# A change to a kernel

A Trainium2 kernel in raw Bass. Each change is traced through the code before it is run; then its result is given, and at the end why.

## The inputs

From the reference program:

~~~python
D_MODEL = 2048
BATCH = 1
SEQ = 256
DEPTH = 1
N_MEM = 256
BRANCH_W = 1024
N_BRANCH = 3
CHUNK = 128
SG_GROUPS = 8
SG_GROUP_W = BRANCH_W // SG_GROUPS
SSM_GROUP_W = 16
SSM_GROUPS = BRANCH_W // SSM_GROUP_W
SSM_STATE = 64
XA_HEADS = 4
XA_HEAD_DIM = BRANCH_W // XA_HEADS
N_IN = 7 * BRANCH_W + N_BRANCH * D_MODEL
EPS = 1e-6
DT_MIN = 1e-3
DT_MAX = 1e-1
EIG_CLIP = 1e-4
N_MIXERS = 2
GRID_W = 64
N_HEADS = 16
HEAD_DIM = D_MODEL // N_HEADS
WIN_H_MAX = 8
WIN_W = 16
CONV_WIDTH = 31
D_FF = 4 * D_MODEL
N_CONV_LAYERS = (DEPTH + N_MIXERS - 1) // N_MIXERS
N_NA_LAYERS = DEPTH // N_MIXERS
NORM_EPS = 1e-5
_drawn_inputs = setup_inputs
def setup_inputs(seed=0):
    out = dict(first_inputs(seed))
    for name, value in second_inputs(seed + 1).items():
        if name != "x":
            out[name + "_2"] = value
    return out
def setup_inputs(seed=0):
    import zlib
    import numpy as np
    out = dict(_drawn_inputs(seed))
    spreads = {}
    factors = {'mem_norm_g': 8.0,
     'sg_ln_g': 18.998,
     'sg_ln_b': 64.0,
     'ssm_a_re': 64.0,
     'ssm_a_im': 27.88,
     'ssm_log_dt': 28.112,
     'ssm_b_re': 38.296,
     'ssm_b_im': 38.296,
     'ssm_c_re': 37.992,
     'ssm_c_im': 38.536,
     'glu_w': 16.614,
     'glu_b': 64.0,
     'norm_mix_g_2': 6.061,
     'norm_ffn_g_2': 3.997,
     'final_norm_g_2': 7.809,
     'conv_b_pw1_2': 6.134,
     'conv_b_dw_2': 10.161,
     'conv_ln_g_2': 5.571,
     'conv_ln_b_2': 6.591,
     'conv_b_pw2_2': 4.078,
     'sg_b': 3.342}
    for name, (base, spread) in spreads.items():
        noise = np.random.default_rng([zlib.crc32(name.encode()), seed]).standard_normal(out[name].shape)
        drawn = base * np.exp(spread * noise) if base else spread * noise
        out[name] = __import__('jax').numpy.asarray(drawn.astype(out[name].dtype))
    for name, factor in factors.items():
        out[name] = (out[name] * factor).astype(out[name].dtype)
    return out
~~~

## The kernel

This version passes the check below. Parts that the changes do not touch are left out, as marked.

~~~python
import math
from contextlib import ExitStack
import numpy as np
import concourse.bass as bass
from concourse import mybir
F32 = mybir.dt.float32
F32R = mybir.dt.float32r
I32 = mybir.dt.int32
ALU = mybir.AluOpType
ACT = mybir.ActivationFunctionType
AX = mybir.AxisListType.X
T = 256
RAW, WN = 7, 4
CH = 1024
MAGIC = 12582912.0
C_OFF = {}
_n = 0
for _name, _w in (("pre", 16), ("memg", 16), ("post", 16), ("glub", 8), ("d", 8), ("mix", 16), ("ffn", 16),
                  ("fin", 16), ("bpw1", 32), ("bdw", 16), ("lng", 16), ("lnb", 16), ("bpw2", 16),
                  ("glng", 8), ("glnb", 8), ("wdw", 496), ("are", 32), ("aim", 32), ("ldt", 32), ("iota", 16)):
    C_OFF[_name] = (_n, _w)
    _n += _w
NCONST = _n
class Job:
    def __init__(self, stage, t, kind, name, idx, nch):
        self.stage, self.t, self.kind, self.name, self.idx, self.nch = stage, t, kind, name, idx, nch
        self.banks, self.before, self.members = [], [], ()
        self.end = self.half = self.comb = self.evac = self.col = self.grp = 0
        self.tells = False
# ... lines 30 to 86 left out
    def one(stage, t, kind, name, idx, nch):
        group(Job(stage, t, kind, name, idx, nch))
# ... lines 89 to 141 left out
ON_PE = (4, 7, 10, 13, 14, 15)
ON_DVE = [t for t in range(16) if t not in ON_PE]
STEP, JOBS = plan()
NC = len(STEP)
ENDED = {}
# ... lines 147 to 149 left out
AT = {(j.stage, j.t): j for j in JOBS}
def end(stage, t):
    return AT[stage, t].end
def first(stage, t=0):
    return next(c for c in range(NC) if STEP[c][0] is AT[stage, t])
P1, P1_END = first("p1g"), end("cv", 15)
def ended(c, stage):
    return next((j for j in ENDED.get(c, ()) if j.stage == stage), None)
PLAIN = {c for c in range(NC) if STEP[c][0].kind == "C"}
ON_POOL = {c for c in range(4, 32, 2)} | (set(range(P1, P1_END + 12)) - set(range(P1_END, P1_END + 3)) -
                                             PLAIN)
LOW_V, LOW_G, HIGH = {}, {}, {}
# ... lines 162 to 165 left out
RX = 5
MEM_SQ, MEM_R = 17, 23
MEM_N = 26
S5_SET, S5_SIN, S5_STEP = 50, 67, 5
BIAS = 36
S5 = 81
Q_ORDER = (3, 0, 1, 2)
LN_V, Z = 48, 55
ATT = 112
GELU, GELU_STEP = 168, 11
class Waits:
    def __init__(self, e):
        self.e, self.seen, self.n = e, {}, 0
    def wait_ge(self, sem, v):
        if self.seen.get(id(sem), 0) < v:
            self.e.wait_ge(sem, v)
            self.seen[id(sem)] = v
    def own(self):
        self.n += 1
        return 1
class HiLo:
    def __init__(self, both, n):
        self.hi, self.lo = both[:, 0:n, :], both[:, n:2 * n, :]
        self.both = both.rearrange("p (h n) t -> p h n t", h=2)
# ... lines 190 to 225 left out
TAPS = taps_plan()
PIVOT, NEXT = end("gt", 8) + 2, end("gt", 12) + 2
OUT, FFN = first("out"), first("up")
CENTRED = ((0, 4), (4, 4), (8, 4), (12, 1), (13, 2), (15, 1))
NORMED = ((0, 1), (1, 1)) + tuple((t, 2) for t in range(2, 16, 2))
NORMED_FOR = [next(n + 1 for n, (t, nt) in enumerate(NORMED) if t <= k < t + nt) for k in range(16)]
POST = end("out", 15)
HIGH_POST = range(POST + 3, POST + 11)
LN2 = P1_END
LAST_PAD = end("gt", 15)
HIGH_LN = range(LN2 + 4, LN2 + 10)
def hybrid(nc, a, out):
    with ExitStack() as ctx:
        _build(nc, a, out, ctx)
def _build(nc, a, out, ctx):
    def sem(name):
        return ctx.enter_context(nc.semaphore(name))
    ctx.enter_context(nc.sbuf_tensor("arena", [128, 212800 // 4], F32))
    base = 16512
    def at(name, off, n, dt=F32):
        return nc.alloc_sbuf_tensor_at(name, [128, n], dt, offset=base + off)[:, :]
    K1 = 1024
# ... lines 248 to 250 left out
    o_YX = o_YA + 16 * K1
    o_YB = o_YX + 16 * K1
    o_X = o_YB + 16 * K1
    o_M = o_X + 16 * K1
    o_F = o_M + 16 * K1
# ... lines 256 to 259 left out
    def tiles(name, off, n, dt=F32):
        return at(name, off, n * T, dt).rearrange("p (n t) -> p n t", t=T)
    def pair2(name, off):
        return at(name, off, 512).rearrange("p (r t) -> p r t", r=2)
    Hr = tiles("Hr", o_H, 32, F32R)
# ... lines 265 to 277 left out
    uT = tiles("uT", o_F + 8 * K1, 8)
    Bs = at("Bs", o_F + 16 * K1, 2048).rearrange("p (r t n) -> p r t n", r=2, t=8)
    Cs = at("Cs", o_F + 24 * K1, 2048).rearrange("p (r k n) -> p r k n", r=2, k=32)
    tab = at("tab", o_F + 32 * K1, 2048).rearrange("p (s w k n) -> p s w k n", s=2, w=2, k=32)
    sq0 = tiles("sq0", o_YB, 16)
    ang = at("ang", o_YB, 1024)
    angt = at("angt", o_YB + 4 * K1, 1024)
    ct = at("ct", o_YB + 8 * K1, 2048).rearrange("p (r k n) -> p r k n", r=2, k=32)
    sv = at("sv", o + 4 * K1, 512).rearrange("p (i n) -> p i n", n=32)
    wcs = [pair2(f"wcs{i}", o_YB + 2 * i * K1) for i in range(2)]
    wsc = pair2("wsc", o_YB + 4 * K1)
    wpt = pair2("wpt", o_YB + 6 * K1)
    wm1 = pair2("wm1", o_YB + 8 * K1)
    wm2 = pair2("wm2", o_YB + 10 * K1)
    wn = [pair2(f"wn{i}", o_YB + (12 + 2 * i) * K1) for i in range(2)]
    wn_early = [pair2(f"wnE{i}", o_YX + (12 + 2 * i) * K1) for i in range(2)]
    wn_late = [pair2(f"wnL{i}", o_X + (12 + 2 * i) * K1) for i in range(2)]
    sgw = at("sgw", o_F, 1024).rearrange("p (g t) -> p g t", g=8)
    sgb = at("sgb", o_F + 4 * K1, 1024).rearrange("p (g t) -> p g t", g=8)
    qT = tiles("qT", o_X, 8)
    KT = tiles("KT", o_X + 8 * K1, 8)
    vn = at("vn", o_M, 2048).rearrange("p (c n) -> p c n", c=2)
    zb = tiles("zb", o_M + 8 * K1, 8)
    pT = at("pT", o_YX, 512).rearrange("p (m t) -> p m t", m=2)
    F0 = tiles("F0", o_F, 16)
    upad = [at(f"upad{i}", o_F + 28 * K1 + i * 1152, 286) for i in range(4)]
    F1 = tiles("F1", o_YB, 16)
    fold = [tiles(f"fold{i}", o_F + (8 + 4 * i) * K1, 4) for i in range(2)]
    wide = [at(f"wide{i}", o_F + i * 1152, 288) for i in range(6)]
# ... lines 307 to 312 left out
    bank = [ctx.enter_context(nc.psum_tensor(f"bank{i}", [128, 512], F32))[:, :] for i in range(8)]
# ... lines 314 to 327 left out
    hb = small[:, 16:32]
    r_mem, r_x = Pb
    st = small[:, 32:64]
    mA = keep[0]
    def cv(name, i=0):
        off = C_OFF[name][0] + i
        return cst[:, off:off + 1]
    def cvs(name):
        off, width = C_OFF[name]
        return cst[:, off:off + width]
    rr = cvs("ldt")
    def states(tt, q):
        return wn[q] if q < 2 else (wn_early if tt < 4 else wn_late)[q - 2]
    S5_BANK = (3, 4, 5, 6)
    def row(ap):
        return ap.rearrange("p (o t) -> p o t", o=1)
    s_raw = [sem(f"s_raw{i}") for i in range(RAW)]
    s_cst0, s_cst, s_bc, s_sg, s_out = sem("s_cst0"), sem("s_cst"), sem("s_bc"), sem("s_sg"), sem("s_out")
    s_x = [sem(f"s_x{i}") for i in range(4)]
    s_mem = [sem(f"s_mem{i}") for i in range(4)]
    s_xa = [sem(f"s_xagain{i}") for i in range(4)]
    s_v, s_a, s_p = sem("s_v"), sem("s_a"), sem("s_p")
    s_hi, s_low_v, s_low_g, s_mm = sem("s_hi"), sem("s_low_v"), sem("s_low_g"), sem("s_mm")
    s_half, s_comb, s_evac = sem("s_half"), sem("s_comb"), sem("s_evac")
    s_sum, s_mean, s_eps, s_root, s_rstd = sem("s_sum"), sem("s_mean"), sem("s_eps"), sem("s_root"), sem("s_rstd")
    s_ones, s_id = sem("s_ones"), sem("s_id")
    s_x0h, s_x0l, s_xq = sem("s_x0h"), sem("s_x0l"), sem("s_xq")
    s_xn, s_hh, s_hl = sem("s_xn"), sem("s_hh"), sem("s_hl")
    s_mq, s_mn, s_mh, s_ml = sem("s_mq"), sem("s_mn"), sem("s_mh"), sem("s_ml")
    s_u = sem("s_u")
    s_ang, s_sin, s_s5 = sem("s_ang"), sem("s_sin"), sem("s_s5")
    s_tab, s_bu, s_m, s_n, s_n4, s_cy, s_s5y = (sem("s_tab"), sem("s_bu"), sem("s_m"), sem("s_n"), sem("s_n4"),
                                               sem("s_cy"), sem("s_s5y"))
    s_gq, s_gpoly, s_gth, s_gy, s_gph, s_gpl = (sem("s_gq"), sem("s_gpoly"), sem("s_gth"), sem("s_gy"),
                                                sem("s_gph"), sem("s_gpl"))
    s_glb, s_glt, s_glu = sem("s_glb"), sem("s_glt"), sem("s_glu")
    s_tril, s_wsum, s_bias = sem("s_tril"), sem("s_wsum"), sem("s_bias")
    s_vmean, s_vc, s_vsq, s_veps, s_vroot, s_vrstd, s_vn = (sem("s_vmean"), sem("s_vc"), sem("s_vsq"), sem("s_veps"),
                                                            sem("s_vroot"), sem("s_vrstd"), sem("s_vn"))
    s_zmm, s_z, s_zu = sem("s_zmm"), sem("s_z"), sem("s_zu")
    s_sil, s_gm, s_gh, s_gl = sem("s_sil"), sem("s_gm"), sem("s_gh"), sem("s_gl")
    s_gate, s_mg, s_mgh, s_mgl = sem("s_gate"), sem("s_mg"), sem("s_mgh"), sem("s_mgl")
    s_sc, s_max, s_exp, s_soft, s_tr, s_pt, s_pv, s_o = (sem("s_sc"), sem("s_max"), sem("s_exp"), sem("s_soft"),
                                                         sem("s_tr"), sem("s_pt"), sem("s_pv"), sem("s_o"))
    s_psq, s_f0, s_fsq, s_xsq = sem("s_psq"), sem("s_f0"), sem("s_fsq"), sem("s_xsq")
# ... lines 373 to 385 left out
    def kept(j):
        return None if j.kind == "C" else {"au": scr[2 * j.t % 4], "ag": scr[(2 * j.t + 1) % 4], "g0": scr[j.t % 4], "xg": scr[j.t % 4],
                "g2": scr[j.t % 2], "b2": scr[2 + j.t % 2], "g1": Xf[:, j.t % 16, :], "glu": scr[j.t % 4],
                "bg": scr[j.t % 4], "b1": scr[j.t % 4], "bx": uT[:, j.t % 8, :], "q": qT[:, j.t % 8, :],
                "k": KT[:, j.t % 8, :], "b0": Mf[:, j.t % 16, :], "out": scrB[j.t % 2], "a": scrB[2 * j.t % 8],
                "gt": scrB[(2 * j.t + 1) % 8], "up": scrB[j.t % 8]}[j.stage]
    def done(w, j):
        if j.grp:
            w.wait_ge(s_grp, j.grp)
        else:
            w.wait_ge(s_mm, j.end)
    def of(j):
        return bank[j.banks[0]][:, j.col:j.col + T]
    def slot(t):
        return bank[4 + t % 2][:, 0:T]
    def conv_done(w, ts):
        w.wait_ge(s_conv, sum(t <= max(ts) for t in ON_DVE))
        for t in ON_PE:
            if t in ts:
                w.wait_ge(s_evac, AT["cv", t].evac)
    def sync(e):
        w = Waits(e)
        def chunk(c):
            j, i = STEP[c]
            e.dma_start(raw[:, c % RAW, :], a[j.name][j.idx, i, :, :]).then_inc(s_raw[c % RAW], 16)
        def shift(t):
            i = ON_PE.index(t)
            w.wait_ge(s_pad, t + 1)
            e.dma_start(a["padded"][i, :, :], wide[i]).then_inc(s_away, 16)
            w.wait_ge(s_away, 16 * (i + 1))
            for r in range(4):
                e.dma_start(shifted[i][32 * r:32 * r + 32, :, :], a["padded"][i, :, :].rearrange(
                    "(g c) x -> c g x", g=4)[:, :, r:r + 284]).then_inc(s_shift[i % 3], 16)
# ... lines 419 to 429 left out
        for c in range(1, NC + 1):
# ... lines 431 to 443 left out
            if c in (10, 14):
                e.dma_start(Cs[:, c // 4 - 2, :, :], a["CT"][:, c // 4 - 2, :, :]).then_inc(s_bc, 16)
            if c == 16:
                e.dma_start(sgw[:, :, :], a["sgw"]).then_inc(s_sg, 16)
# ... lines 448 to 457 left out
    def gpsimd(e):
        w = Waits(e)
        def low(c):
            if c not in ON_POOL:
                return
            w.wait_ge(s_hi, HIGH[c])
            if c >= P1 + 3:
                w.wait_ge(s_rstd, 4)
            if c >= P1_END + 3:
                w.wait_ge(s_wide, 3)
            e.tensor_tensor(wl[:, c % RAW, :], raw[:, c % RAW, :], wh[:, c % WN, :].bitcast(F32),
                            ALU.subtract).then_inc(s_low_g, 1)
        def tables(n):
            k = n // 4 * 4 + Q_ORDER[n % 4]
            cs = wcs[n % 2]
            d, p = (x.rearrange("p r (a b) -> p r a b", a=16) for x in (cs, wpt))
            def sides(r, j):
                return (tab[:, 0, r, k, :][:, :, None].broadcast_to((128, 16, 16)),
                        tab[:, 1, j, k, :][:, None, :].broadcast_to((128, 16, 16)))
            w.wait_ge(s_s5, 1)
            if n >= 2:
                w.wait_ge(s_n, n - 1)
            e.tensor_tensor(d[:, 0, :, :], *sides(0, 0), ALU.mult)
            e.tensor_tensor(d[:, 1, :, :], *sides(1, 0), ALU.mult).then_inc(s_p, w.own())
            if n >= 1:
                w.wait_ge(s_tab, n)
            e.tensor_tensor(p[:, 0, :, :], *sides(0, 1), ALU.mult)
            e.tensor_tensor(p[:, 1, :, :], *sides(1, 1), ALU.mult).then_inc(s_p, w.own())
            w.wait_ge(s_p, w.n)
            e.tensor_tensor(cs[:, 0, :], cs[:, 0, :], wpt[:, 1, :], ALU.subtract)
            e.tensor_tensor(cs[:, 1, :], cs[:, 1, :], wpt[:, 0, :], ALU.add).then_inc(s_tab, 1)
        e.memset(ident, 0.0).then_inc(s_p, w.own())
        w.wait_ge(s_p, w.n)
        e.affine_select(out=ident, in_=ident, compare_op=ALU.not_equal, fill=1.0, base=0, pattern=[[-1, 128]],
                        channel_multiplier=1).then_inc(s_id, 1)
        for c in range(1, NC):
# ... lines 494 to 499 left out
            if c == OUT:
                w.wait_ge(s_tab, 32)
                e.memset(unit, 1.0).then_inc(s_unit, 1)
            if c == P1 + 10:
# ... lines 504 to 510 left out
    def scalar(e):
        w = Waits(e)
        def high(c):
            if c in PLAIN:
                return
            w.wait_ge(s_raw[c % RAW], 16 * (c // RAW + 1))
            if c >= WN:
                w.wait_ge(s_mm, c - WN + 1)
            e.activation(wh[:, c % WN, :], raw[:, c % RAW, :], ACT.Copy).then_inc(s_hi, 1)
        def root(n, dst):
            w.wait_ge(s_eps, n)
            e.activation(dst, dst, ACT.Sqrt).then_inc(s_root, 1)
        def half(j, dst, **kw):
            w.wait_ge(s_mm, j.end)
            e.activation(dst, bank[j.banks[0]][:, T:2 * T], ACT.Copy, **kw).then_inc(s_half, 1)
        def gated(j, n, pair, **kw):
            s = kept(j)
            w.wait_ge(s_comb, j.comb)
            e.activation(s, s, ACT.Silu).then_inc(s_sil, 1)
            w.wait_ge(s_gm, n + 1)
            e.activation(pair.hi[:, j.t, :], s, ACT.Copy, **kw).then_inc(s_gh, 1)
        def evac(j):
# ... lines 533 to 561 left out
            elif j.stage in ("g0", "g2", "g1"):
# ... lines 563 to 570 left out
                else:
                    w.wait_ge(s_gm, 16)
                    w.wait_ge(s_o, 8)
                    if t >= 12:
                        w.wait_ge(s_cy, 8)
                half(j, kept(j))
                w.wait_ge(s_comb, j.comb)
# ... lines 578 to 580 left out
                half(j, Mf[:, t, :])
            elif j.stage == "b2":
                w.wait_ge(s_gl, 16)
                if t >= 2:
                    w.wait_ge(s_mg, 16 + t - 1)
                half(j, kept(j))
            elif j.stage == "xg":
                w.wait_ge(s_mg, 16)
                if t >= 4:
                    w.wait_ge(s_gl, 8 + t - 3)
                half(j, kept(j))
                w.wait_ge(s_o, 8)
                gated(j, 8 + t, yx)
            elif j.stage == "glu":
                w.wait_ge(s_mg, 32)
                if t >= 4:
                    w.wait_ge(s_glu, t - 3)
                half(j, kept(j))
                w.wait_ge(s_glb, t + 1)
                e.activation(kept(j), kept(j), ACT.Tanh).then_inc(s_glt, 1)
            elif j.stage == "bg":
                w.wait_ge(s_glu, 8)
                if t >= 4:
                    w.wait_ge(s_gl, 16 + t - 3)
                half(j, kept(j))
                w.wait_ge(s_cy, 8)
                gated(j, 16 + t, yb, scale=0.25)
            elif j.stage == "b1":
# ... lines 609 to 612 left out
            elif j.stage == "out":
                if t == 0:
                    e.preload_act_table(ACT.Sqrt)
                w.wait_ge(s_gm, 24)
                w.wait_ge(s_cy, 8)
                w.wait_ge(s_o, 8)
                if t >= 2:
# ... lines 620 to 668 left out
        def softmax(c):
            h, i = divmod(c - ATT, 12)
            n, s = 2 * h + i // 5, i // 5
            if i < 10 and i % 5 == 1:
                w.wait_ge(s_max, n + 1)
                w.wait_ge(s_s5, 1)
                e.activation(Pb[s], bank[7][:, 0:T], ACT.Exp, bias=stat[:, 4 * s:4 * s + 1],
                             accum_out=stat[:, 4 * s + 1:4 * s + 2]).then_inc(s_exp, 1)
            elif i < 10 and i % 5 == 4:
                w.wait_ge(s_tr, n + 1)
                w.wait_ge(s_mm, end("v", 1))
                e.activation(pT[:, :, s * 128:s * 128 + 128], bank[7][:, 256:512].rearrange("p (m t) -> p m t", m=2),
                             ACT.Copy).then_inc(s_pt, 1)
            elif i >= 10:
                n = 2 * h + i - 10
                w.wait_ge(s_pv, n + 1)
                e.activation(qT[:, n, :], bank[7][:, 0:T], ACT.Copy).then_inc(s_o, 1)
        def norm_v(c):
# ... lines 687 to 702 left out
        def gelu(c):
            t, i = divmod(c - GELU, GELU_STEP)
            s = Pb[t % 2]
            if i == 0:
                w.wait_ge(s_s5y, t + 1)
                w.wait_ge(s_tr, 8)
                if t >= 2:
                    w.wait_ge(s_gy, t - 1)
                e.activation(s, uT[:, t, :], ACT.Square).then_inc(s_gq, 1)
            elif i == 2:
                w.wait_ge(s_gpoly, t + 1)
                e.activation(s, s, ACT.Tanh, scale=math.sqrt(2 / math.pi)).then_inc(s_gth, 1)
            elif i == 4:
                w.wait_ge(s_gy, t + 1)
                w.wait_ge(s_mm, end("b0", 15))
                e.activation(gp.hi[:, t, :], uT[:, t, :], ACT.Copy, scale=0.5).then_inc(s_gph, 1)
        def out_first(t):
            j = AT["out", t]
            w.wait_ge(s_comb, j.comb)
            if t >= 2:
                w.wait_ge(s_psum, t - 1)
            e.activation(scrB[2 + t % 2], kept(j), ACT.Square).then_inc(s_psq, 1)
            e.activation(F0[:, t, :], kept(j), ACT.Copy, scale=cv("post", t)).then_inc(s_f0, 1)
        def out_second(t):
            w.wait_ge(s_f0, t + 1)
            if t >= 2:
                w.wait_ge(s_fsum, t - 1)
            e.activation(scrB[4 + t % 2], F0[:, t, :], ACT.Square).then_inc(s_fsq, 1)
# ... lines 731 to 747 left out
        def conv_squares(n):
            t0, nt = CENTRED[n]
            w.wait_ge(s_ctr, n + 1)
            e.activation(F1[:, t0:t0 + nt, :], Mf[:, t0:t0 + nt, :], ACT.Square).then_inc(s_lsq, 1)
        def norm_conv():
            conv_squares(5)
            w.wait_ge(s_lneps, 1)
            e.activation(st[:, 10:12], st[:, 10:12], ACT.Sqrt).then_inc(s_lnroot, 1)
            e.preload_act_table(ACT.Silu)
            for n, (t0, nt) in enumerate(NORMED):
# ... lines 758 to 851 left out
    def vector(e):
        w = Waits(e)
        def low(c):
            if c in ON_POOL or c in PLAIN:
                return
            w.wait_ge(s_hi, HIGH[c])
            e.tensor_tensor(wl[:, c % RAW, :], raw[:, c % RAW, :], wh[:, c % WN, :].bitcast(F32),
                            ALU.subtract).then_inc(s_low_v, 1)
        def tree():
            n = 16
            while n > 2:
                n //= 2
                e.tensor_tensor(sq0[:, 0:n, :], sq0[:, 0:n, :], sq0[:, n:2 * n, :], ALU.add).then_inc(s_v, w.own())
                w.wait_ge(s_v, w.n)
            e.tensor_tensor(sq0[:, 0:1, :], sq0[:, 0:1, :], sq0[:, 1:2, :], ALU.add).then_inc(s_sum, 1)
        def rstd(n, dst, eps):
            w.wait_ge(s_mean, n)
            e.tensor_scalar(dst, bank[7][:, 0:T], eps, None, ALU.add).then_inc(s_eps, 1)
            w.wait_ge(s_root, n)
            e.reciprocal(dst, dst).then_inc(s_rstd, 1)
        def scaled(i, buf, gname, r, s_scaled, s_high, pair, s_low):
            if i < 8:
                e.scalar_tensor_tensor(buf[:, 2 * i, :], buf[:, 2 * i, :], cv(gname, 2 * i), r, ALU.mult, ALU.mult)
                e.scalar_tensor_tensor(buf[:, 2 * i + 1, :], buf[:, 2 * i + 1, :], cv(gname, 2 * i + 1), r, ALU.mult,
                                       ALU.mult).then_inc(s_scaled, 1)
            if i >= 2:
                u = 2 * i - 4
                w.wait_ge(s_high, i - 1)
                e.tensor_tensor(pair.lo[:, u:u + 2, :], buf[:, u:u + 2, :], pair.hi[:, u:u + 2, :].bitcast(F32),
                                ALU.subtract).then_inc(s_low, 1)
        def add_half(j, dst):
            w.wait_ge(s_half, j.half)
            e.tensor_tensor(dst, dst, bank[j.banks[0]][:, 0:T], ALU.add).then_inc(s_comb, 1)
        def gated(j, n, other, pair, scale=None):
            s = kept(j)
            w.wait_ge(s_sil, n + 1)
            e.tensor_tensor(s, s, other, ALU.mult).then_inc(s_gm, 1)
            w.wait_ge(s_gh, n + 1)
            w.wait_ge(s_gm, n + 1)
            if scale is None:
                e.tensor_tensor(pair.lo[:, j.t, :], s, pair.hi[:, j.t, :].bitcast(F32), ALU.subtract).then_inc(s_gl, 1)
            else:
                e.scalar_tensor_tensor(pair.lo[:, j.t, :], s, scale, pair.hi[:, j.t, :].bitcast(F32), ALU.mult,
                                       ALU.subtract).then_inc(s_gl, 1)
        def evac(j):
            t, bk = j.t, bank[j.banks[0]]
            if j.stage == "bx":
                add_half(j, uT[:, t, :])
                w.wait_ge(s_comb, j.comb)
                w.wait_ge(s_rstd, 1)
                e.tensor_tensor(uT[:, t, :], uT[:, t, :], r_x, ALU.mult).then_inc(s_u, 1)
            elif j.stage == "q":
                w.wait_ge(s_half, j.half)
# ... lines 905 to 925 left out
            elif j.stage in ("b2", "b1"):
                n = (16 if j.stage == "b2" else 32) + t + 1
                gate = kept(AT["g2" if j.stage == "b2" else "g1", t])
                add_half(j, kept(j))
                w.wait_ge(s_comb, j.comb)
                w.wait_ge(s_gate, n)
                e.scalar_tensor_tensor(kept(j), gate, 1.0, kept(j), ALU.add, ALU.mult).then_inc(s_v, w.own())
                w.wait_ge(s_v, w.n)
                w.wait_ge(s_mg, n - 16)
                e.tensor_tensor(Mf[:, t, :], Mf[:, t, :], kept(j), ALU.add).then_inc(s_mg, 1)
            elif j.stage == "xg":
                add_half(j, kept(j))
                if t >= 4:
                    w.wait_ge(s_cy, 4)
                gated(j, 8 + t, qT[:, t, :], yx)
            elif j.stage == "glu":
                add_half(j, kept(j))
                w.wait_ge(s_comb, j.comb)
                e.tensor_scalar(kept(j), kept(j), cv("glub", t), 0.5, ALU.add, ALU.mult).then_inc(s_glb, 1)
                w.wait_ge(s_glt, t + 1)
                w.wait_ge(s_gph, t + 1)
                e.scalar_tensor_tensor(uT[:, t, :], kept(j), 1.0, uT[:, t, :], ALU.add, ALU.mult).then_inc(s_glu, 1)
            elif j.stage == "bg":
                add_half(j, kept(j))
                w.wait_ge(s_glu, t + 1)
# ... lines 951 to 956 left out
                taps(("before", j.end))
# ... lines 958 to 989 left out
            elif j.stage == "p2":
# ... lines 991 to 997 left out
                e.scalar_tensor_tensor(h2.lo[:, t, :], Xf[:, t, :], cv("ffn", t), h2.hi[:, t, :].bitcast(F32), ALU.mult,
                                       ALU.subtract).then_inc(s_h2l, 1)
                w.wait_ge(s_fq, t + 1)
                if t == 0:
# ... lines 1002 to 1005 left out
            elif j.stage == "up":
# ... lines 1007 to 1015 left out
                e.tensor_tensor(hid.lo[:, t % 16, :], s, hid.hi[:, t % 16, :].bitcast(F32),
                                ALU.subtract).then_inc(s_hidl, 1)
            elif j.stage == "dn":
                x = Xf[:, t % 16, :]
# ... lines 1020 to 1030 left out
        TWO_PI = 2 * math.pi
# ... lines 1032 to 1034 left out
        def reduce_angle(x, t):
            w.wait_ge(s_v, w.n)
            e.tensor_scalar(t, x, 1 / TWO_PI, MAGIC, ALU.mult, ALU.add).then_inc(s_v, w.own())
            w.wait_ge(s_v, w.n)
            e.tensor_scalar(t, t, -MAGIC, None, ALU.add).then_inc(s_v, w.own())
            yield
            for c in (c1, c2, c3):
                w.wait_ge(s_v, w.n)
                e.scalar_tensor_tensor(x, t, -c, x, ALU.mult, ALU.add).then_inc(s_v, w.own())
            yield
        def vexp(dst, x, t1, t2):
# ... lines 1046 to 1061 left out
            for i, c in enumerate((1 / 720, 1 / 120, 1 / 24, 1 / 6, 0.5, 1.0)):
                w.wait_ge(s_v, w.n)
                e.scalar_tensor_tensor(dst, dst, c, x, ALU.add, ALU.mult).then_inc(s_v, w.own())
                if i == 0:
                    e.tensor_tensor(t1, t1, t2, ALU.subtract).then_inc(s_v, w.own())
                if i == 3:
                    yield
# ... lines 1069 to 1077 left out
        V = lambda i: sv[:, i, :]
# ... lines 1079 to 1108 left out
        def s5_scales():
# ... lines 1110 to 1126 left out
            e.tensor_tensor(V(13), V(13), V(14), ALU.add).then_inc(s_v, w.own())
            e.tensor_tensor(V(15), V(15), V(0), ALU.subtract).then_inc(s_v, w.own())
            w.wait_ge(s_v, w.n)
            e.tensor_tensor(V(13), V(13), V(11), ALU.mult).then_inc(s_v, w.own())
# ... lines 1131 to 1135 left out
            w.wait_ge(s_v, w.n)
            e.tensor_tensor(ct[:, 0, :, :], Cs[:, 0, :, :], ci, ALU.mult).then_inc(s_v, w.own())
            yield
            w.wait_ge(s_v, w.n)
            e.tensor_tensor(Cs[:, 0, :, :], Cs[:, 0, :, :], cr, ALU.mult).then_inc(s_v, w.own())
            e.tensor_tensor(ct[:, 1, :, :], Cs[:, 1, :, :], ci, ALU.mult).then_inc(s_v, w.own())
            yield
            w.wait_ge(s_v, w.n)
            e.tensor_tensor(Cs[:, 1, :, :], Cs[:, 1, :, :], cr, ALU.mult).then_inc(s_v, w.own())
            yield
            e.tensor_tensor(Cs[:, 0, :, :], Cs[:, 0, :, :], ct[:, 1, :, :], ALU.subtract).then_inc(s_v, w.own())
            yield
            w.wait_ge(s_v, w.n)
            e.tensor_scalar(rr, V(7), 1.0, None, ALU.mult).then_inc(s_v, w.own())
            e.scalar_tensor_tensor(Cs[:, 1, :, :], Cs[:, 1, :, :], -1.0, ct[:, 0, :, :], ALU.mult,
                                   ALU.subtract).then_inc(s_s5, 1)
        def s5_main(c):
            n, i = divmod(c - S5, S5_STEP)
            tt, q = n // 4, Q_ORDER[n % 4]
            k, bv = 4 * tt + q, bank[S5_BANK[q]].rearrange("p (r t) -> p r t", r=2)
            cb = wcs[n % 2][:, 0:1, :].broadcast_to((128, 2, T))
            sb = wcs[n % 2][:, 1:2, :].broadcast_to((128, 2, T))
            if i == 1:
                if n >= 5 and n % 4 == 1:
                    s5_out(tt - 1)
                w.wait_ge(s_bu, tt + 1)
                w.wait_ge(s_tab, n + 1)
                w.wait_ge(s_s5, 1)
                if n >= 1:
                    w.wait_ge(s_n4, n)
                e.tensor_tensor(wm1, bv, cb, ALU.mult).then_inc(s_v, w.own())
                e.tensor_tensor(wm2, bv, sb, ALU.mult).then_inc(s_m, 1)
            elif i == 2:
                w.wait_ge(s_m, n + 1)
                e.tensor_tensor(wm1[:, 0, :], wm1[:, 0, :], wm2[:, 1, :], ALU.add).then_inc(s_v, w.own())
                e.tensor_tensor(wm1[:, 1, :], wm1[:, 1, :], wm2[:, 0, :], ALU.subtract).then_inc(s_v, w.own())
                rb = rr[:, k:k + 1].broadcast_to((128, T))
                w.wait_ge(s_v, w.n - 1)
                e.tensor_tensor_scan(wsc[:, 0, :], rb, wm1[:, 0, :], 0.0, ALU.mult, ALU.add).then_inc(s_v, w.own())
                w.wait_ge(s_v, w.n - 1)
                e.tensor_tensor_scan(wsc[:, 1, :], rb, wm1[:, 1, :], 0.0, ALU.mult, ALU.add).then_inc(s_v, w.own())
            elif i == 3:
                w.wait_ge(s_v, w.n)
                e.tensor_tensor(wm1, wsc, cb, ALU.mult).then_inc(s_v, w.own())
                e.tensor_tensor(wm2, wsc, sb, ALU.mult).then_inc(s_n, 1)
            elif i == 4:
                w.wait_ge(s_n, n + 1)
                w.wait_ge(s_cy, tt)
                if tt >= 4:
                    w.wait_ge(s_sc, 8)
                else:
                    w.wait_ge(s_mm, end("v", 1))
                st = states(tt, q)
                e.tensor_tensor(st[:, 0, :], wm1[:, 0, :], wm2[:, 1, :], ALU.subtract).then_inc(s_v, w.own())
                e.tensor_tensor(st[:, 1, :], wm1[:, 1, :], wm2[:, 0, :], ALU.add).then_inc(s_n4, 1)
        def s5_out(t):
            w.wait_ge(s_cy, t + 1)
            e.scalar_tensor_tensor(uT[:, t, :], uT[:, t, :], cv("d", t), bank[6][:, 0:T], ALU.mult,
                                   ALU.add).then_inc(s_s5y, 1)
        def gelu(c):
            t, i = divmod(c - GELU, GELU_STEP)
            s, y = Pb[t % 2], uT[:, t, :]
            if i == 1:
                w.wait_ge(s_gq, t + 1)
                e.tensor_scalar(s, s, 0.044715, 1.0, ALU.mult, ALU.add).then_inc(s_v, w.own())
                w.wait_ge(s_v, w.n)
                w.wait_ge(s_s5y, t + 1)
                e.tensor_tensor(s, s, y, ALU.mult).then_inc(s_gpoly, 1)
            elif i == 3:
                w.wait_ge(s_gth, t + 1)
                e.scalar_tensor_tensor(y, s, 1.0, y, ALU.add, ALU.mult).then_inc(s_gy, 1)
            elif i == 4:
                w.wait_ge(s_gph, t + 1)
                w.wait_ge(s_gy, t + 1)
                e.scalar_tensor_tensor(gp.lo[:, t, :], y, 0.5, gp.hi[:, t, :].bitcast(F32), ALU.mult,
                                       ALU.subtract).then_inc(s_gpl, 1)
        def norm_v(c):
            if c == LN_V:
# ... lines 1214 to 1229 left out
        def bias_row(c):
            if c == BIAS:
                w.wait_ge(s_cst, 16)
                e.tensor_scalar(cvs("glnb"), cvs("glnb"), 2048.0, None, ALU.mult).then_inc(s_v, w.own())
                w.wait_ge(s_v, w.n)
            elif c in (BIAS + 2, BIAS + 4):
                h = (c - BIAS) // 2 - 1
                w.wait_ge(s_wsum, h + 1)
                w.wait_ge(s_sg, 32)
                for g in range(4 * h, 4 * h + 4):
                    e.scalar_tensor_tensor(sgb[:, g, :], bank[7][:, (g % 4) * 128:(g % 4) * 128 + 128], cv("glnb", g),
                                           sgb[:, g, :], ALU.mult, ALU.add).then_inc(s_bias, 1)
# ... lines 1242 to 1254 left out
        def softmax(c):
            h, i = divmod(c - ATT, 12)
            n, s = 2 * h + i // 5, i // 5
            mx, sm = stat[:, 4 * s:4 * s + 1], stat[:, 4 * s + 1:4 * s + 2]
            if i < 10 and i % 5 == 1:
                w.wait_ge(s_sc, n + 1)
                e.reduce_max(mx, bank[7][:, 0:T], AX).then_inc(s_v, w.own())
                w.wait_ge(s_v, w.n)
                e.tensor_scalar(mx, mx, -1.0, None, ALU.mult).then_inc(s_max, 1)
            elif i < 10 and i % 5 == 2:
                w.wait_ge(s_exp, n + 1)
                e.reciprocal(sm, sm).then_inc(s_v, w.own())
                w.wait_ge(s_v, w.n)
                e.tensor_scalar(Pb[s], Pb[s], sm, None, ALU.mult).then_inc(s_soft, 1)
        def out_first(t):
            w.wait_ge(s_psq, t + 1)
            if t == 0:
                e.tensor_scalar(keep[0], scrB[2], 1.0, None, ALU.mult).then_inc(s_psum, 1)
            else:
                w.wait_ge(s_psum, t)
                e.tensor_tensor(keep[0], keep[0], scrB[2 + t % 2], ALU.add).then_inc(s_psum, 1)
# ... lines 1276 to 1292 left out
        def across(v, n, s_done):
            e.tensor_tensor(dg[:, n:n + 2, :], ident[:, None, :].broadcast_to((128, 2, 128)),
                            v[:, :, None].broadcast_to((128, 2, 128)), ALU.mult).then_inc(s_done, 1)
        def post(c):
# ... lines 1297 to 1322 left out
            def x1a(t):
                w.wait_ge(s_wide, 1)
                w.wait_ge(s_f0, t + 1)
                e.tensor_tensor(half6, F0[:, t, :], bank[6][:, 0:T], ALU.mult).then_inc(s_v, w.own())
            def x1(t):
                w.wait_ge(s_v, w.n)
                e.tensor_tensor(Xf[:, t, :], Xf[:, t, :], half6, ALU.add).then_inc(s_v, w.own())
# ... lines 1330 to 1335 left out
            for t in range(16):
# ... lines 1337 to 1347 left out
                e.tensor_tensor(h1.lo[:, t, :], slot(t), h1.hi[:, t, :].bitcast(F32),
                                ALU.subtract).then_inc(s_h1l, 1)
            for i in range(4):
                e.memset(upad[i], 0.0).then_inc(s_v, w.own())
# ... lines 1352 to 1373 left out
        def centre(n):
            t0, nt = CENTRED[n]
            m = Mf[:, t0:t0 + nt, :]
            w.wait_ge(s_mA, 1)
            conv_done(w, range(t0, t0 + nt))
            e.tensor_tensor(m, m, row(mA).broadcast_to((128, nt, T)), ALU.subtract).then_inc(s_ctr, 1)
        def norm_conv():
            m, sq = st[:, 14:16], st[:, 16:18]
            mm, rs, mr = st[:, 8:10], st[:, 10:12], st[:, 12:14]
            centre(5)
            w.wait_ge(s_lnm, 1)
            e.tensor_scalar(st[:, 14:18], bank[7][:, 0:4], 1.0, None, ALU.mult).then_inc(s_v, w.own())
            w.wait_ge(s_v, w.n)
            e.tensor_tensor(mm, m, m, ALU.mult).then_inc(s_v, w.own())
            w.wait_ge(s_v, w.n)
            e.scalar_tensor_tensor(rs, sq, 1e-5, mm, ALU.add, ALU.subtract).then_inc(s_lneps, 1)
            w.wait_ge(s_lnroot, 1)
            e.reciprocal(rs, rs).then_inc(s_v, w.own())
# ... lines 1392 to 1394 left out
            e.tensor_tensor(dg, ident[:, None, :].broadcast_to((128, 4, 128)),
                            st[:, 10:14][:, :, None].broadcast_to((128, 4, 128)), ALU.mult).then_inc(s_dg, 1)
            def times(n):
                t0, nt = NORMED[n]
                f = Mf[:, t0:t0 + nt, :]
                w.wait_ge(s_wide, 3)
                w.wait_ge(s_ctr, 6)
                w.wait_ge(s_lsq, 6)
                e.tensor_tensor(f, f, row(bank[6][:, 0:T]).broadcast_to((128, nt, T)),
                                ALU.mult).then_inc(s_v, w.own())
            def low_part(n):
                t0, nt = NORMED[n]
                w.wait_ge(s_cph, n + 1)
                e.tensor_tensor(cp.lo[:, t0:t0 + nt, :],
                                bank[4 + n % 2][:, 0:nt * T].rearrange("p (n t) -> p n t", n=nt),
                                cp.hi[:, t0:t0 + nt, :].bitcast(F32), ALU.subtract).then_inc(s_cpl, 1)
            times(0)
            for n, (t0, nt) in enumerate(NORMED):
                f = Mf[:, t0:t0 + nt, :]
                w.wait_ge(s_v, w.n)
                e.tensor_tensor(f, f, row(bank[6][:, T:2 * T]).broadcast_to((128, nt, T)),
                                ALU.subtract).then_inc(s_lns, 1)
                if n + 1 < len(NORMED):
                    times(n + 1)
# ... lines 1419 to 1422 left out
        for i in range(4):
            for t in range(4 * i, 4 * i + 4):
                w.wait_ge(s_x0h, t + 1)
                e.scalar_tensor_tensor(hp0.lo[:, t, :], Xf[:, t, :], cv("pre", t), hp0.hi[:, t, :].bitcast(F32),
                                       ALU.mult, ALU.subtract).then_inc(s_x0l, 1)
            if i < 3:
                low(i)
# ... lines 1430 to 1434 left out
        for c in range(1, NC + 1):
# ... lines 1436 to 1474 left out
            if j is not None:
# ... lines 1476 to 1478 left out
                e.scalar_tensor_tensor(mgp.lo[:, t, :], Mf[:, t, :], 0.5, mgp.hi[:, t, :].bitcast(F32), ALU.mult,
                                       ALU.subtract).then_inc(s_mgl, 1)
            if ended(c - 2, "out") and c < POST:
                out_second(ended(c - 2, "out").t)
# ... lines 1483 to 1518 left out
    def tensor(e):
        w = Waits(e)
        ACTS = {"bx": (hp0, s_x0l, 1, 0), "q": (hp, s_hl, 2, 0), "av": (hp, s_hl, 2, 0), "k": (mp, s_ml, 2, 0),
# ... lines 1522 to 1527 left out
        def ready(per, k):
            return k // per + 1 if per else NORMED_FOR[k]
# ... lines 1530 to 1609 left out
        def stats(src, col, first_part=False):
            for h in range(2):
                ins = e.matmul(bank[7][:, col + h:col + h + 1], src[:, h * 128:h * 128 + 128], ones[:, 0:1],
                               start=first_part and h == 0, stop=False, skip_group_check=True)
            return ins
        def mean(src):
            w.wait_ge(s_ones, 1)
            e.matmul(bank[7][:, 0:T], ones, src, start=True, stop=True).then_inc(s_mean, 1)
        def bu(tt):
            w.wait_ge(s_u, tt + 1)
            w.wait_ge(s_bc, 64)
            w.wait_ge(s_evac, AT["v", 1].evac)
            w.wait_ge(s_m, 4 * tt)
            w.wait_ge(s_s5y, tt - 1)
            for r in range(2):
                for q in range(4):
                    ins = e.matmul(bank[S5_BANK[q]][:, r * T:(r + 1) * T], Bs[32 * q:32 * q + 32, r, tt, :],
                                   uT[32 * q:32 * q + 32, tt, :], start=True, stop=True)
            ins.then_inc(s_bu, 1)
        def cy(tt):
            w.wait_ge(s_n4, 4 * tt + 4)
            w.wait_ge(s_s5, 1)
            w.wait_ge(s_m, min(4 * tt + 5, 32))
            for r in range(2):
                for q in range(4):
                    ins = e.matmul(bank[6][32 * q:32 * q + 32, 0:T], Cs[:, r, 4 * tt + q, :], states(tt, q)[:, r, :],
                                   start=r == 0, stop=r == 1)
            ins.then_inc(s_cy, 1)
        def softmax(c):
            h, i = divmod(c - ATT, 12)
            n, s = 2 * h + i // 5, i // 5
            if i < 10 and i % 5 == 0:
                w.wait_ge(s_comb, AT["k", 7].comb)
                w.wait_ge(s_z, 4)
                if n > 0:
                    w.wait_ge(s_pt, n)
                    w.wait_ge(s_o, 2 * h)
                for d in range(2):
                    ins = e.matmul(bank[7][:, 0:T], qT[:, 2 * h + d, s * 128:s * 128 + 128], KT[:, 2 * h + d, :],
                                   start=d == 0, stop=d == 1)
                ins.then_inc(s_sc, 1)
            elif i < 10 and i % 5 == 4:
                w.wait_ge(s_soft, n + 1)
                w.wait_ge(s_id, 1)
                for m in range(2):
                    ins = e.transpose(bank[7][:, 256 + m * 128:256 + m * 128 + 128], Pb[s][:, m * 128:m * 128 + 128],
                                      ident)
                ins.then_inc(s_tr, 1)
            elif i >= 10:
                n = 2 * h + i - 10
                w.wait_ge(s_evac, AT["v", 1].evac)
                w.wait_ge(s_pt, 2 * h + 2)
                w.wait_ge(s_o, n)
                for m in range(2):
                    ins = e.matmul(bank[7][:, 0:T], Vn[:, m, n * 128:n * 128 + 128], pT[:, m, :], start=m == 0,
                                   stop=m == 1)
                ins.then_inc(s_pv, 1)
        def taps(c, j):
            w.wait_ge(s_raw[c % RAW], 16 * (c // RAW + 1))
            w.wait_ge(s_shift[j.idx % 3], 64 * (j.idx // 3 + 1))
            for m in range(8):
                for g in range(4):
                    n = 32 * (8 * g + m)
                    ins = e.matmul(bank[j.banks[0]][32 * g:32 * g + 32, 0:T], raw[:, c % RAW, n:n + 32],
                                   shifted[j.idx][:, g, 4 * m:4 * m + T], start=m == 0, stop=m == 7)
            ins.then_inc(s_mm, 1)
        def sum_of(bk, src, ts, first_part=False, last_part=False):
            for t in ts:
                ins = e.matmul(bank[bk][:, 0:T], ones, src[:, t, :], start=first_part and t == ts[0],
                               stop=last_part and t == ts[-1])
            return ins
        def sums_conv():
            w.wait_ge(s_mA, 1)
            w.wait_ge(s_ctr, 4)
            stats(Mf[:, 12, :], 0, first_part=True)
            w.wait_ge(s_lsq, 4)
            stats(F1[:, 12, :], 2)
            w.wait_ge(s_fold, 4)
            for t in range(2):
                stats(fold[0][:, t, :], 0)
        def norm_conv():
# ... lines 1691 to 1703 left out
            w.wait_ge(s_dg, 3)
            e.matmul(bank[6], unit, dg, start=True, stop=True).then_inc(s_wide, 1)
        for c in range(NC):
            if c == RX:
# ... lines 1708 to 1713 left out
            if c in (BIAS + 1, BIAS + 3):
# ... lines 1715 to 1717 left out
                if h == 1:
                    w.wait_ge(s_bias, 4)
                e.matmul(bank[7], ones, sgw[:, 4 * h:4 * h + 4, :], start=True, stop=True).then_inc(s_wsum, 1)
            if Z <= c < Z + 8 and (c - Z) % 2 == 0:
                i = (c - Z) // 2
# ... lines 1723 to 1742 left out
            if c == POST:
# ... lines 1744 to 1757 left out
                w.wait_ge(s_unit, 1)
                w.wait_ge(s_s5y, 8)
                w.wait_ge(s_dg, 1)
                e.matmul(bank[6][:, 0:T], unit, dg[:, 0:2, :], start=True, stop=True).then_inc(s_wide, 1)
                w.wait_ge(s_eps, 4)
                w.wait_ge(s_dg, 2)
                e.matmul(bank[7][:, T:2 * T], unit, dg[:, 2:4, :], start=True, stop=True).then_inc(s_wide, 1)
            if c == PIVOT:
                conv_done(w, range(4))
                w.wait_ge(s_eps, 4)
                sum_of(7, Mf, range(4), first_part=True, last_part=True).then_inc(s_piv, 1)
            if c == LN2 - 1:
                sums_conv()
# ... lines 1771 to 1781 left out
        def _(e):
            sync(e)
        @block.gpsimd
        def _(e):
            gpsimd(e)
        @block.scalar
        def _(e):
            scalar(e)
        @block.vector
        def _(e):
            vector(e)
        @block.tensor
        def _(e):
            tensor(e)
def kernel(**x):
# ... lines 1797 to 1799 left out
    def cols(v):
        return np.asarray(v).reshape(-1, 128).T
    def tilesT(w):
        k, n = w.shape
        return np.ascontiguousarray(w.reshape(k // 1024, 8, 128, n // 128, 128).transpose(3, 0, 2, 1, 4)
                                    .reshape(n // 128, k // 1024, 128, 1024))
    def tilesM(w):
        k, n = w.shape
        return np.ascontiguousarray(w.reshape(k // 256, 2, 128, n // 512, 512).transpose(3, 0, 2, 1, 4)
                                    .reshape(n // 512, k // 256, 128, 1024))
    def actT(v):
        return np.ascontiguousarray(v[0].reshape(256, 16, 128).transpose(2, 1, 0))
# ... lines 1812 to 1824 left out
    BT = np.zeros((128, 2, 8, 128), f)
    CT = np.zeros((128, 2, 32, 32), f)
# ... lines 1827 to 1833 left out
    CV = np.zeros((6, 1, 4, 32, 4, 8, 32), f)
# ... lines 1835 to 1859 left out
    aps = {k: nc.dram_tensor(f"in_{k}", v.shape, mybir.dt.from_np(v.dtype), kind="ExternalInput").ap()
           for k, v in arrays.items()}
    aps["padded"] = nc.dram_tensor("padded", (6, 128, 288), F32).ap()
    out = nc.dram_tensor("out_y", (128, 16, 256), F32, kind="ExternalOutput").ap()
# ... lines 1864 to 1868 left out
~~~

## The check

Each version is built for the chip and then run in the instruction-level simulator with its race detector on. The run must end, and the outputs must be finite and agree with the reference within bounds. A version can fail by a data race, a semaphore race, a deadlock, NaN or inf, wrong values, a read of memory that it has not written, or a refusal by the build. The simulator fills memory that was never written with NaN and refuses most reads of bytes that still belong to an earlier tile.

## Change 1, to the kernel above

~~~diff
--- before.py
+++ after.py
@@ -289,9 +289,10 @@
     wpt = pair2("wpt", o_YB + 6 * K1)
     wm1 = pair2("wm1", o_YB + 8 * K1)
     wm2 = pair2("wm2", o_YB + 10 * K1)
-    wn = [pair2(f"wn{i}", o_YB + (12 + 2 * i) * K1) for i in range(2)]
-    wn_early = [pair2(f"wnE{i}", o_YX + (12 + 2 * i) * K1) for i in range(2)]
-    wn_late = [pair2(f"wnL{i}", o_X + (12 + 2 * i) * K1) for i in range(2)]
+    by_cos, by_sin = [[pair2(f"turned_{name}{i}", at_k)
+                       for i, at_k in enumerate([o_YB + (12 + k) * K1] + [o_YX + (e + k) * K1 for e in early] +
+                                                [o_F + k * K1, o_F + (4 + k) * K1, o_X + (12 + k) * K1])]
+                      for name, k, early in (("c", 0, (2, 6, 12)), ("s", 2, (2, 8, 12)))]
     sgw = at("sgw", o_F, 1024).rearrange("p (g t) -> p g t", g=8)
     sgb = at("sgb", o_F + 4 * K1, 1024).rearrange("p (g t) -> p g t", g=8)
     qT = tiles("qT", o_X, 8)
@@ -337,7 +338,8 @@
         return cst[:, off:off + width]
     rr = cvs("ldt")
     def states(tt, q):
-        return wn[q] if q < 2 else (wn_early if tt < 4 else wn_late)[q - 2]
+        i = q if q == 0 or tt < 4 else q + 3
+        return by_cos[i], by_sin[i]
     S5_BANK = (3, 4, 5, 6)
     def row(ap):
         return ap.rearrange("p (o t) -> p o t", o=1)
@@ -356,8 +358,8 @@
     s_mq, s_mn, s_mh, s_ml = sem("s_mq"), sem("s_mn"), sem("s_mh"), sem("s_ml")
     s_u = sem("s_u")
     s_ang, s_sin, s_s5 = sem("s_ang"), sem("s_sin"), sem("s_s5")
-    s_tab, s_bu, s_m, s_n, s_n4, s_cy, s_s5y = (sem("s_tab"), sem("s_bu"), sem("s_m"), sem("s_n"), sem("s_n4"),
-                                               sem("s_cy"), sem("s_s5y"))
+    s_tab, s_bu, s_m, s_n, s_cy, s_s5y = (sem("s_tab"), sem("s_bu"), sem("s_m"), sem("s_n"), sem("s_cy"),
+                                         sem("s_s5y"))
     s_gq, s_gpoly, s_gth, s_gy, s_gph, s_gpl = (sem("s_gq"), sem("s_gpoly"), sem("s_gth"), sem("s_gy"),
                                                 sem("s_gph"), sem("s_gpl"))
     s_glb, s_glt, s_glu = sem("s_glb"), sem("s_glt"), sem("s_glu")
@@ -590,6 +592,8 @@
                     w.wait_ge(s_gl, 8 + t - 3)
                 half(j, kept(j))
                 w.wait_ge(s_o, 8)
+                if t >= 2:
+                    w.wait_ge(s_cy, 4)
                 gated(j, 8 + t, yx)
             elif j.stage == "glu":
                 w.wait_ge(s_mg, 32)
@@ -935,7 +939,7 @@
                 e.tensor_tensor(Mf[:, t, :], Mf[:, t, :], kept(j), ALU.add).then_inc(s_mg, 1)
             elif j.stage == "xg":
                 add_half(j, kept(j))
-                if t >= 4:
+                if t >= 2:
                     w.wait_ge(s_cy, 4)
                 gated(j, 8 + t, qT[:, t, :], yx)
             elif j.stage == "glu":
@@ -1161,37 +1165,35 @@
                 w.wait_ge(s_bu, tt + 1)
                 w.wait_ge(s_tab, n + 1)
                 w.wait_ge(s_s5, 1)
-                if n >= 1:
-                    w.wait_ge(s_n4, n)
                 e.tensor_tensor(wm1, bv, cb, ALU.mult).then_inc(s_v, w.own())
                 e.tensor_tensor(wm2, bv, sb, ALU.mult).then_inc(s_m, 1)
             elif i == 2:
                 w.wait_ge(s_m, n + 1)
                 e.tensor_tensor(wm1[:, 0, :], wm1[:, 0, :], wm2[:, 1, :], ALU.add).then_inc(s_v, w.own())
                 e.tensor_tensor(wm1[:, 1, :], wm1[:, 1, :], wm2[:, 0, :], ALU.subtract).then_inc(s_v, w.own())
+            elif i == 3:
                 rb = rr[:, k:k + 1].broadcast_to((128, T))
                 w.wait_ge(s_v, w.n - 1)
                 e.tensor_tensor_scan(wsc[:, 0, :], rb, wm1[:, 0, :], 0.0, ALU.mult, ALU.add).then_inc(s_v, w.own())
                 w.wait_ge(s_v, w.n - 1)
                 e.tensor_tensor_scan(wsc[:, 1, :], rb, wm1[:, 1, :], 0.0, ALU.mult, ALU.add).then_inc(s_v, w.own())
-            elif i == 3:
+            elif i == 4:
                 w.wait_ge(s_v, w.n)
-                e.tensor_tensor(wm1, wsc, cb, ALU.mult).then_inc(s_v, w.own())
-                e.tensor_tensor(wm2, wsc, sb, ALU.mult).then_inc(s_n, 1)
-            elif i == 4:
-                w.wait_ge(s_n, n + 1)
                 w.wait_ge(s_cy, tt)
                 if tt >= 4:
+                    w.wait_ge(s_pv, 8)
                     w.wait_ge(s_sc, 8)
                 else:
                     w.wait_ge(s_mm, end("v", 1))
-                st = states(tt, q)
-                e.tensor_tensor(st[:, 0, :], wm1[:, 0, :], wm2[:, 1, :], ALU.subtract).then_inc(s_v, w.own())
-                e.tensor_tensor(st[:, 1, :], wm1[:, 1, :], wm2[:, 0, :], ALU.add).then_inc(s_n4, 1)
+                sc, ss = states(tt, q)
+                e.tensor_tensor(sc, wsc, cb, ALU.mult).then_inc(s_v, w.own())
+                e.tensor_tensor(ss, wsc, sb, ALU.mult).then_inc(s_n, 1)
         def s5_out(t):
             w.wait_ge(s_cy, t + 1)
             e.scalar_tensor_tensor(uT[:, t, :], uT[:, t, :], cv("d", t), bank[6][:, 0:T], ALU.mult,
-                                   ALU.add).then_inc(s_s5y, 1)
+                                   ALU.add).then_inc(s_v, w.own())
+            w.wait_ge(s_v, w.n)
+            e.tensor_tensor(uT[:, t, :], uT[:, t, :], bank[6][:, T:2 * T], ALU.subtract).then_inc(s_s5y, 1)
         def gelu(c):
             t, i = divmod(c - GELU, GELU_STEP)
             s, y = Pb[t % 2], uT[:, t, :]
@@ -1627,13 +1629,16 @@
                                    uT[32 * q:32 * q + 32, tt, :], start=True, stop=True)
             ins.then_inc(s_bu, 1)
         def cy(tt):
-            w.wait_ge(s_n4, 4 * tt + 4)
+            w.wait_ge(s_n, 4 * tt + 4)
             w.wait_ge(s_s5, 1)
             w.wait_ge(s_m, min(4 * tt + 5, 32))
-            for r in range(2):
+            for q in range(4):
+                e.matmul(bank[6][32 * q:32 * q + 32, T:2 * T], Cs[:, 0, 4 * tt + q, :], states(tt, q)[1][:, 1, :],
+                         start=True, stop=True)
+            for i, (r, by, part) in enumerate(((0, 0, 0), (1, 0, 1), (1, 1, 0))):
                 for q in range(4):
-                    ins = e.matmul(bank[6][32 * q:32 * q + 32, 0:T], Cs[:, r, 4 * tt + q, :], states(tt, q)[:, r, :],
-                                   start=r == 0, stop=r == 1)
+                    ins = e.matmul(bank[6][32 * q:32 * q + 32, 0:T], Cs[:, r, 4 * tt + q, :],
+                                   states(tt, q)[by][:, part, :], start=i == 0, stop=i == 2)
             ins.then_inc(s_cy, 1)
         def softmax(c):
             h, i = divmod(c - ATT, 12)
~~~

### Trace

1. The hunks in order.
- Buffers: `wn`, `wn_early` and `wn_late` (2 KiB each) become `by_cos[0..6]` and `by_sin[0..6]`.
- `states(tt, q)` returns a pair, index `q` if `q == 0 or tt < 4`, else `q + 3`.
- Semaphore `s_n4` is dropped.
- ScalarE `xg` gains `s_cy >= 4` for t >= 2; VectorE `xg` moves that wait from t >= 4 to t >= 2.
- `s5_main`: the `s_n4` wait goes, the scans move to i == 3, the two rotations move to i == 4 and write the states directly, and `s_pv >= 8` is added.
- `s5_out`: a second op subtracts `bank[6][:, T:2 * T]`.
- `cy`: 16 matmuls instead of 8, using both halves of bank 6, and waiting on `s_n`.

2. Addresses.
- `by_cos` (k = 0): YB+12K; YX+2K, 6K, 12K; F+0, F+4K; X+12K.
- `by_sin` (k = 2, early (2, 8, 12)): YB+14K; YX+4K, 10K, 14K; F+2K, F+6K; X+14K.
- Each is 512 fp32 = 2 KiB. YX therefore holds [2,8) and [10,16) KiB, F [0,8), X [12,16), YB [12,16). No two overlap. `uT` starts at F+8K and `wm2` ends at YB+12K. The fourteen names differ (`turned_c0`..`turned_s6`), and `k` and `early` are bound by the outer comprehension.

3. Arithmetic. The old code formed st0 = w0·cos − w1·sin and st1 = w1·cos + w0·sin, then y = C0·st0 + C1·st1. The new triples (0,0,0), (1,0,1), (1,1,0) give C0·w0cos + C1·w1cos + C1·w0sin in 0:T. The separate matmul gives C0·w1sin in T:2T, and `s5_out` subtracts it. Signs and halves match.

4. Does `start` on 0:T harm T:2T? The Trainium skill's PSUM page says `first_mm` clears bits over the bank × quadrant, not data. The T:2T matmul for each quadrant is issued earlier and is complete as a group, since nothing is added to it later. Within 0:T, i = 0 starts each quadrant, then i = 1 and 2 add, and each q has its own 32 partitions. One output is 256 columns of one bank. Closed.

5. Bank 6 against other users. `bu(tt+1)` fills bank 6 for q = 3, which is n = 4tt+4 because `Q_ORDER` starts with 3. `cy` waits `s_m >= min(4 * tt + 5, 32)`, so both halves have been read. `bu(tt+1)` waited `s_s5y >= tt`, so `s5_out(tt-1)` is over before `cy(tt)`. For tt = 7, `s_m >= 32` lies behind `s5_out(6)` (n = 29) on VectorE. `s_s5y` now sits on the second read, and that read follows a wait for the first. Closed.

6. Work buffers on VectorE without `s_n4`.
- n = 1, i == 1 rewrites `wm1` and `wm2`. Their last readers are the adds and scans of n = 0. The i == 4 wait `w.wait_ge(s_v, w.n)` came after both scans, and each carries an own increment, so all are finished.
- Scan n = 1 rewrites `wsc`, read by the `ss` multiply of n = 0, which increments `s_n`. No VectorE line waits on `s_n`. However i == 2 waits `s_m >= 2`, met by a multiply issued after `ss` on the same engine. The Trainium skill calls the VectorE queue strict FIFO with a pipeline flush after every op, but warns that the flush is no visibility fence without a semaphore. Here a semaphore on a later op is waited. Closed.

7. Is `w.n - 1` still right after the move to i == 3? Let the two adds leave w.n = m + 2. The first wait asks at least m+1, the `wm1[:, 0, :]` add. Scan 0 makes w.n = m+3, and the second wait asks m+2, the subtract. Any other VectorE work in between only raises w.n, and the wait becomes stronger. The RAW is covered.

8. `wcs` reuse. `tables(n)` waits `s_n >= n - 1`. `s_n` now rises once per n on `ss`, the last reader of `cb`/`sb` for that n, so slot n-2 is free. `cy(tt)` waits `s_n >= 4 * tt + 4`, one increment for each of four states. Closed.

9. State reuse. The first writes (n = 0, c = 85) wait `s_mm >= end("v", 1)`. The wider YX range was formerly used only at 12–16K; `pT` holds 0–2K and is not touched. Where `mp` lies is left out, but the old YX tiles relied on the same release. For tt = 1..7, `s_cy >= tt` covers the reads by `cy(tt-1)`.

10. Is F 0–8K free for tt >= 4? `sgw` and `sgb` lie there. `s_sc >= 8` follows from score matmuls that waited `s_z >= 4`, after the spatial matmuls. `KT` at X+12K is covered by `s_sc >= 8`. `Vn` is allocated in left-out lines; should it share F, `s_pv >= 8` is the completion of its last reader. Later, `F0` is written after ScalarE's `out` waits `s_cy >= 8`, and `g1` in X for t >= 12 has the same wait.

11. `yx` against the early states. With hi at t KiB and lo at 8+t KiB, xg t = 0, 1 write 0, 1, 8 and 9 KiB, exactly the holes left by the layout. t = 2 writes 2 and 10 KiB, which hold states. Both engines now wait `s_cy >= 4`, the last early use. Closed.

12. Can the earlier waits deadlock? `cy(3)` needs `s_n` 16 (n = 15, i == 4, c = 160) and `s_m` 17 (n = 16, i == 1, c = 162). VectorE must reach 162 before it blocks on xg t = 2. `plan` is left out. The stages that xg's waits and the other constants put before it are bx, q, av, k, v, au, ag (16 chunks each), b0 (16) and g0 (32), 160 chunks in all. xg t = 2 would then end at 166. VectorE already waits `s_cy >= 4` at c = 165, so `cy(3)` must be reachable by then. ScalarE also blocks only near 166.

13. The added `s_pv >= 8` is met at VectorE c = 165. Its producer is PE step 112+36+11 = 159, which needs `s_pt` 8 from ScalarE step 157 and `s_o` 7. `s_pt` 8 needs `s_soft` 8 from VectorE step 155. None needs VectorE at 165. No cycle.

14. Operands. The new matmuls take fp32 SBUF tiles with 128 partitions and 32 stationary columns. The subtract has one PSUM input. Both are legal for their engines.

15. No fault is found. The riskiest access is the xg write into YX at t = 2, together with its timing. `if t >= 2: w.wait_ge(s_cy, 4)` on both engines closes the hazard, and the step count of 166 against 162 argues against a deadlock. The remaining risk is in the left-out plan and allocations. The forecast is a pass.

Verdict before the run: it passes the check (chance of passing: 88 in 100).

### Result

The version passed the check. It also gave the right result on a Trainium2 chip.

## Why change 1 passed

A near version failed with a data race:

~~~text
RaceCondition: Single-core race (core 0)
WRITE(Xf_54) without proper synchronization with prior op WRITE(turned_c5_87) which is DVE instruction #964, but this WRITE is only synchronized with DVE instructions through #963.
Prior Instruction I-7272 : DVE TensorTensor wait:S[s_v]>=330 out=[dt.float32@turned_c5_87_set:[[512, 128], [1, 512]]] in=[dt.float32@wsc_78_set:[[512, 128], [1, 512]], dt.float32@wcs1_77_set:[[512, 128], [0, 2], [1, 256]]] op=AluOpType.mult  update:S[s_v]++1
Current Instruction I-3300 : ACT Activation out=[dt.float32@Xf_54_set+2048:[[4096, 128], [1, 256]]] in=[dt.float32@bank1_set+256:[[512, 128], [1, 256]], 0, 1, 0] func=ActivationFunctionType.Copy  update:S[s_half]++1
~~~

From that version to this one:

~~~diff
--- before.py
+++ after.py
@@ -292,5 +292,5 @@
     by_cos, by_sin = [[pair2(f"turned_{name}{i}", at_k)
                        for i, at_k in enumerate([o_YB + (12 + k) * K1] + [o_YX + (e + k) * K1 for e in early] +
-                                                [o_F + k * K1, o_X + (8 + k) * K1, o_X + (12 + k) * K1])]
+                                                [o_F + k * K1, o_F + (4 + k) * K1, o_X + (12 + k) * K1])]
                       for name, k, early in (("c", 0, (2, 6, 12)), ("s", 2, (2, 8, 12)))]
     sgw = at("sgw", o_F, 1024).rearrange("p (g t) -> p g t", g=8)
~~~

The tight place is where the late rotated states (tt >= 4) go. `states` gives q = 2 index 5. Here that is `o_F + (4 + k) * K1`: F+4K for cos and F+6K for sin.

The near version put index 5 at `o_X + (8 + k) * K1`, so X+8K to X+12K. Those bytes are `Xf` tiles 8 to 11. The `g1` stage writes `Xf[:, j.t % 16, :]` through `half`, and its printed wait for the end of the late states, `if t >= 12: w.wait_ge(s_cy, 8)`, does not apply to tile 8. The message shows the consequence. The ScalarE write at `Xf_54_set+2048` is tile 8 (2048 / 256), and it is ordered with DVE only through #963. The `turned_c5_87` multiply is #964.

In F the next printed user is `F0`. The `out` stage, which feeds it, waits `w.wait_ge(s_cy, 8)`, so all state writes and reads are over. The states kept at X+12K are tiles 12 to 15, which the t >= 12 wait covers. The old kernel kept its late states for q = 2 and 3 there, under that same wait, and those for q = 0 and 1 in YB; it used no lower part of X for states.

On the entering side, `s_sc >= 8` follows scores that waited `s_z >= 4`. The last readers of `sgw` and `sgb` are in left-out lines. The rule is that a later compute write to reused bytes must be ordered, by a wait or a barrier, after every use of them on other engines. It comes from the code and the message.

The trace in hindsight. The forecast was right. Step 10 decided it: it names both later writers, `F0` behind `s_cy >= 8` and `g1` in X "for t >= 12" behind the same wait, which is the limit the near version crossed. It did not say that tile 8 of X, below 12 KiB, would be unprotected.

Recounted: 16 matmuls, c = 85, 160, 162 and 165, PE step 159, and the free `yx` holes at 0, 1, 8 and 9 KiB all hold.

Steps 9, 10 and 12 rested partly on left-out lines: the place of `mp`, the place of `Vn`, and the stage order in `plan`. The pass settles in the simulator that the order does not deadlock and that the F reuse does not race; the chip run gave the right result.

To carry over. When scratch tiles move into a region that another stage fills tile by tile, turn the byte offset into that stage's tile indices and check that its wait for the scratch's last use covers every one, since a guard such as `if t >= 12` protects only the bytes from that tile on.
